# A change to a kernel

A Trainium2 kernel in Tile for eight cores. Each change is traced through the code before it is run; then its result is given, and at the end why.

## The reference

~~~python
import math
import jax, jax.numpy as jnp
from jax import lax
import numpy as np
D_MODEL = 1024
BATCH = 1
SEQ = 256
DEPTH = 1
N_META = 16
CONV_W = D_MODEL // 2
CONV_GROUPS = 8
LRU_W = D_MODEL // 2
LRU_HEADS = 8
D_MIX = CONV_W + LRU_W
D_IN = 2 * CONV_W + 2 * LRU_W
CONV_K = 31
LRU_CONV_K = 4
RG_C = 8.0
N_EXPERTS = 32
TOP_K = 4
D_EXPERT = D_MODEL
SWIGLU_ALPHA = 1.702
SWIGLU_LIMIT = 7.0
NORM_EPS = 1e-6
LN_EPS = 1e-5
kernel_name = "hymba_conformer_rglru_moe_block"
def rms_norm(x, g):
    x32 = x.astype(jnp.float32)
    y = x32 * lax.rsqrt(jnp.mean(x32 * x32, axis=-1, keepdims=True) + NORM_EPS)
    return (y * g.astype(jnp.float32)).astype(x.dtype)
def layer_norm(x, g, b):
    x32 = x.astype(jnp.float32)
    mu = jnp.mean(x32, axis=-1, keepdims=True)
    xc = x32 - mu
    y = xc * lax.rsqrt(jnp.mean(xc * xc, axis=-1, keepdims=True) + LN_EPS)
    return (y * g.astype(jnp.float32) + b.astype(jnp.float32)).astype(x.dtype)
def causal_depthwise_conv(x, w, b):
    k = w.shape[0]
    xp = jnp.pad(x, ((0, 0), (k - 1, 0), (0, 0)))
    y = lax.conv_general_dilated(
        xp, w[:, None, :].astype(x.dtype), window_strides=(1,), padding="VALID",
        dimension_numbers=("NWC", "WIO", "NWC"), feature_group_count=x.shape[-1])
    return y + b.astype(x.dtype)
def conformer_conv_group(val, gate, dw_w, dw_b, ln_g, ln_b):
    u = val * jax.nn.sigmoid(gate)
    u = causal_depthwise_conv(u, dw_w, dw_b)
    u = layer_norm(u, ln_g, ln_b)
    return jax.nn.silu(u)
def _lru_combine(left, right):
    a1, b1 = left
    a2, b2 = right
    return a1 * a2, a2 * b1 + b2
def rg_lru(x, w_a, b_a, w_x, b_x, lam):
    bsz, t, c = x.shape
    xh = x.reshape(bsz, t, LRU_HEADS, c // LRU_HEADS)
    r = jax.nn.sigmoid(jnp.einsum("bthi,hij->bthj", xh, w_a).reshape(bsz, t, c) + b_a)
    i = jax.nn.sigmoid(jnp.einsum("bthi,hij->bthj", xh, w_x).reshape(bsz, t, c) + b_x)
    r32 = r.astype(jnp.float32)
    log_a = -RG_C * r32 * jax.nn.softplus(-lam.astype(jnp.float32))
    a = jnp.exp(log_a)
    mult = jnp.sqrt(-jnp.expm1(2.0 * log_a))
    is_start = (jnp.arange(t) == 0)[None, :, None]
    mult = jnp.where(is_start, 1.0, mult)
    bterm = mult * (i.astype(jnp.float32) * x.astype(jnp.float32))
    _, h = lax.associative_scan(_lru_combine, (a, bterm), axis=1)
    return h.astype(x.dtype)
def griffin_group(xin, gin, conv_w, conv_b, w_a, b_a, w_x, b_x, lam):
    y = jax.nn.gelu(gin, approximate=True)
    u = causal_depthwise_conv(xin, conv_w, conv_b)
    u = rg_lru(u, w_a, b_a, w_x, b_x, lam)
    return u * y
def moe_ffn(u, w_router, b_router, w_gu, b_gu, w_down, b_down):
    bsz, t, d = u.shape
    tok = u.reshape(bsz * t, d)
    logits = (tok @ w_router + b_router).astype(jnp.float32)
    vals, idx = lax.top_k(logits, TOP_K)
    wts = jax.nn.softmax(vals, axis=-1)
    gates = jnp.einsum("nk,nke->ne", wts, jax.nn.one_hot(idx, N_EXPERTS, dtype=jnp.float32))
    gates = gates.astype(tok.dtype)
    def expert_step(acc, xs):
        wgu, bgu, wd, bd, g = xs
        hgu = tok @ wgu + bgu
        x_glu = jnp.minimum(hgu[:, 0::2], SWIGLU_LIMIT)
        x_lin = jnp.clip(hgu[:, 1::2], -SWIGLU_LIMIT, SWIGLU_LIMIT)
        act = x_glu * jax.nn.sigmoid(SWIGLU_ALPHA * x_glu) * (x_lin + 1.0)
        out = act @ wd + bd
        return acc + g[:, None] * out, None
    acc, _ = lax.scan(expert_step, jnp.zeros_like(tok), (w_gu, b_gu, w_down, b_down, gates.T))
    return acc.reshape(bsz, t, d)
def setup_float32(seed: int = 0) -> dict:
    key = jax.random.key(0)
    ks = jax.random.split(key, 24)
    f32 = jnp.float32
    L = DEPTH
    nrm = lambda k, shape, fan_in: jax.random.normal(k, shape, f32) * (fan_in ** -0.5)
    small = lambda k, shape, s=0.02: jax.random.normal(k, shape, f32) * s
    blk = LRU_W // LRU_HEADS
    u = jax.random.uniform(ks[14], (L, LRU_W), f32, 0.9, 0.999)
    a0 = u ** (1.0 / RG_C)
    lam = jnp.log(a0) - jnp.log1p(-a0)
    return {
        "x": jax.random.normal(ks[0], (BATCH, SEQ, D_MODEL), f32),
        "meta_tokens": jax.random.normal(ks[1], (N_META, D_MODEL), f32),
        "g_mix": 1.0 + small(ks[2], (L, D_MODEL)),
        "w_in": nrm(ks[3], (L, D_MODEL, D_IN), D_MODEL),
        "conv_dw_w": nrm(ks[4], (L, CONV_K, CONV_W), CONV_K),
        "conv_dw_b": small(ks[5], (L, CONV_W)),
        "conv_ln_g": 1.0 + small(ks[6], (L, CONV_W)),
        "conv_ln_b": small(ks[7], (L, CONV_W)),
        "lru_conv_w": nrm(ks[8], (L, LRU_CONV_K, LRU_W), LRU_CONV_K),
        "lru_conv_b": small(ks[9], (L, LRU_W)),
        "lru_wa": nrm(ks[10], (L, LRU_HEADS, blk, blk), blk),
        "lru_ba": small(ks[11], (L, LRU_W)),
        "lru_wx": nrm(ks[12], (L, LRU_HEADS, blk, blk), blk),
        "lru_bx": small(ks[13], (L, LRU_W)),
        "lru_lambda": lam,
        "w_out": nrm(ks[15], (L, D_MIX, D_MODEL), D_MIX),
        "g_ffn": 1.0 + small(ks[16], (L, D_MODEL)),
        "w_router": nrm(ks[17], (L, D_MODEL, N_EXPERTS), D_MODEL),
        "b_router": small(ks[18], (L, N_EXPERTS), 0.01),
        "w_gate_up": nrm(ks[19], (L, N_EXPERTS, D_MODEL, 2 * D_EXPERT), D_MODEL),
        "b_gate_up": small(ks[20], (L, N_EXPERTS, 2 * D_EXPERT)),
        "w_down": nrm(ks[21], (L, N_EXPERTS, D_EXPERT, D_MODEL), D_EXPERT),
        "b_down": small(ks[22], (L, N_EXPERTS, D_MODEL)),
        "g_final": 1.0 + small(ks[23], (D_MODEL,)),
    }
def reference_float32(x, meta_tokens, g_mix, w_in, conv_dw_w, conv_dw_b, conv_ln_g, conv_ln_b,
              lru_conv_w, lru_conv_b, lru_wa, lru_ba, lru_wx, lru_bx, lru_lambda, w_out,
              g_ffn, w_router, b_router, w_gate_up, b_gate_up, w_down, b_down, g_final):
    bsz = x.shape[0]
    meta = jnp.broadcast_to(meta_tokens[None].astype(x.dtype), (bsz, N_META, D_MODEL))
    h = jnp.concatenate([meta, x], axis=1)
    for l in range(DEPTH):
        u = rms_norm(h, g_mix[l])
        z = u @ w_in[l]
        c_val, c_gate, r_x, r_gate = jnp.split(
            z, [CONV_W, 2 * CONV_W, 2 * CONV_W + LRU_W], axis=-1)
        conv_out = conformer_conv_group(c_val, c_gate, conv_dw_w[l], conv_dw_b[l],
                                        conv_ln_g[l], conv_ln_b[l])
        lru_out = griffin_group(r_x, r_gate, lru_conv_w[l], lru_conv_b[l], lru_wa[l], lru_ba[l],
                                lru_wx[l], lru_bx[l], lru_lambda[l])
        mix = jnp.concatenate([conv_out, lru_out], axis=-1)
        h = h + mix @ w_out[l]
        u = rms_norm(h, g_ffn[l])
        h = h + moe_ffn(u, w_router[l], b_router[l], w_gate_up[l], b_gate_up[l],
                        w_down[l], b_down[l])
    h = rms_norm(h, g_final)
    return h[:, N_META:]
_drawn_inputs = setup_float32
def setup_float32(seed=0):
    import zlib
    import numpy as np
    out = dict(_drawn_inputs(seed))
    spreads = {}
    factors = {'lru_ba': 14.985, 'lru_bx': 10.75, 'b_gate_up': 5.563, 'b_down': 6.398, 'g_final': 8.45}
    for name, (base, spread) in spreads.items():
        noise = np.random.default_rng([zlib.crc32(name.encode()), seed]).standard_normal(out[name].shape)
        drawn = base * np.exp(spread * noise) if base else spread * noise
        out[name] = __import__('jax').numpy.asarray(drawn.astype(out[name].dtype))
    for name, factor in factors.items():
        out[name] = (out[name] * factor).astype(out[name].dtype)
    return out
def setup_inputs():
    return {k: jnp.asarray(v).astype(jnp.bfloat16) for k, v in setup_float32(0).items()}
def reference(**inputs):
    out = reference_float32(**{k: v.astype(jnp.float32) for k, v in inputs.items()})
    return jax.tree.map(lambda v: v.astype(jnp.bfloat16), out)
~~~

## The kernel

This version passes the check below.

~~~python
import concourse.bass as bass
import concourse.tile as tile
from concourse import mybir
A = ("core_a", "core_b", "hbm")
F32 = mybir.dt.float32
BF = mybir.dt.bfloat16
OP = mybir.AluOpType
AF = mybir.ActivationFunctionType
GROUPS = [list(range(8))]
T = 272
NM = 16
C = 64
EXTRA = 256 - C
FB_AFTER = 1
def input_shard_spec():
    return {
        "conv_dw_w": (None, None, A),
        "conv_dw_b": (None, A),
        "conv_ln_g": (None, A),
        "conv_ln_b": (None, A),
        "lru_conv_w": (None, None, A),
        "lru_conv_b": (None, A),
        "lru_wa": (None, A, None, None),
        "lru_ba": (None, A),
        "lru_wx": (None, A, None, None),
        "lru_bx": (None, A),
        "lru_lambda": (None, A),
        "w_out": (None, None, A),
        "w_router": (None, A, None),
        "w_gate_up": (None, A, None, None),
        "b_gate_up": (None, A, None),
        "w_down": (None, A, None, None),
        "b_down": (None, A, None),
    }
class K:
    pass
def kernel(tc, ins, outs):
    nc = tc.nc
    with (
        tc.sbuf_pool(name="const", bufs=1) as cp,
        tc.sbuf_pool(name="w", bufs=30) as wp,
        tc.psum_pool(name="ps", bufs=8) as pp,
    ):
        body(tc, nc, ins, outs, cp, wp, pp)
def body(tc, nc, ins, outs, cp, wp, pp):
    V, S, G, PE, SP = nc.vector, nc.scalar, nc.gpsimd, nc.tensor, nc.sync
    def sb(name, shape, dt, tag=None):
        return cp.tile(shape, dt, name=name, tag=tag or name)
    def ps(name, shape, dt=F32):
        return pp.tile(shape, dt, name=name, tag="ps")
    pid = SP.partition_id()
    pid_v = V.partition_id()
    warm = sb("warm", [128, 512], BF)
    V.memset(warm[:, 0:128], 1.0)
    V.memset(warm[:, 128:512], 1.0)
    onesf = sb("onesf", [128, 128], F32)
    V.memset(onesf[:], 1.0)
    ones = warm[:, 0:128]
    ident = sb("ident", [128, 128], BF)
    G.affine_select(out=ident[:], in_=ones, pattern=[[-1, 128]], compare_op=OP.is_equal,
                    fill=0.0, base=0, channel_multiplier=1)
    identf = sb("identf", [128, 128], F32)
    G.affine_select(out=identf[:], in_=onesf[:], pattern=[[-1, 128]], compare_op=OP.is_equal,
                    fill=0.0, base=0, channel_multiplier=1)
    ssq = sb("ssq", [128, 3], F32)
    V.memset(ssq[:], 1.0)
    nh = sb("nh", [128, 7], F32)
    V.memset(nh[:, 0:6], -0.5)
    V.memset(nh[:, 6:7], 0.5)
    eps = sb("eps", [128, 1], F32)
    V.memset(eps[:], 1e-6)
    sm = sb("sm", [128, 18], F32)
    V.memset(sm[:, 16:17], 0.0)
    S.activation(sm[:, 17:18], sm[:, 16:17], AF.Tanh)
    def warmup(n):
        wps = ps("wps", [128, 512])
        for _ in range(n):
            PE.matmul(wps[:], lhsT=ones, rhs=warm[:], start=True, stop=True)
    pcb = sb("pcb", [128, 4], BF)
    for n, lo, c in (("lru_lambda", 64, 0), ("lru_conv_b", 64, 1), ("conv_ln_g", 0, 2), ("conv_ln_b", 0, 3), ("lru_ba", 64, 2), ("lru_bx", 64, 3)):
        G.dma_start(out=pcb[lo:lo + 64, c:c + 1], in_=ins[n][0:1, :].rearrange("a c -> c a"))
    lamb = pcb[64:128, 0:1]
    warmup(9)
    xm = sb("xm", [NM, 1024], BF)
    xt = sb("xt", [128, 2, 1024], BF, "t4a")
    x0 = ins["x"][0]
    for i in range(2):
        SP.dma_start(out=xt[:, i, :], in_=x0[i * 128:(i + 1) * 128, :])
    gro = sb("gro", [16, 128], BF)
    SP.dma_start(out=xm[:], in_=ins["meta_tokens"][:, :])
    SP.dma_start(out=gro[0:8, :], in_=ins["g_mix"][0].rearrange("(k p) -> k p", p=128))
    win = sb("win", [128, 8, 2, 128], BF, "t4b")
    w_in = ins["w_in"][0]
    for half, lo, base in ((0, 0, 0), (1, 0, 512), (0, 64, 1024), (1, 64, 1536)):
        SP.dma_start(
            out=win[:, :, half, lo:lo + 64],
            in_=w_in[:, bass.ds(pid * 64 + base, 64)].rearrange("(k p) c -> p k c", p=128),
        )
    wgu = ins["w_gate_up"][0]
    wdn = ins["w_down"][0]
    wt = {}
    wlast = {}
    flight = []
    def stream(key, src, shape=(128, 2048), view=None):
        t = wp.tile([128, 2048], BF, name="w", tag="w")
        dst = t[:] if view is None else view(t)
        bi = SP.dma_start(out=dst, in_=src)
        if len(flight) >= 3:
            tc.add_manual_dep(bi.ins, flight[-3].ins.name,
                              mybir.DependencyInfo(mybir.DependencyClass.Sync, mybir.DependencyReason.DATA),
                              reason="bounded weight queue")
        flight.append(bi)
        wt[key] = t
    def gu(e, k):
        stream(("g", e, k), wgu[e, k * 128:(k + 1) * 128, :])
    vr = sb("vr", [35, 128], BF)
    for n, r, c in (("conv_dw_w", 0, 31), ("lru_conv_w", 31, 4)):
        SP.dma_start(out=vr[r:r + c, :].rearrange("r (u c) -> r u c", u=2), in_=ins[n][0].unsqueeze(1).to_broadcast([c, 2, 64]))
    cdb = sb("cdb", [1, 64], BF)
    SP.dma_start(out=cdb[:], in_=ins["conv_dw_b"][0:1, :])
    for k in range(3):
        gu(0, k)
    wax = sb("wax", [128, 2, 64], BF)
    for q, n in enumerate(("lru_wa", "lru_wx")):
        SP.dma_start(out=wax[64:128, q, :], in_=ins[n][0, 0])
    wo = sb("wo", [128, 8, 128], BF)
    for hh in range(2):
        SP.dma_start(
            out=wo[hh * 64:hh * 64 + 64, :, :],
            in_=ins["w_out"][0, hh * 512:(hh + 1) * 512, :].rearrange("(r p) c -> p r c", p=64),
        )
    for k in range(3, 6):
        gu(0, k)
    for e in range(4):
        for k in range(8):
            if (e, k) >= (0, 6):
                gu(e, k)
    for b in range(4):
        for e in range(4):
            src = wdn[e, :, b * 256:(b + 1) * 256].rearrange("(f p) n -> p f n", p=128)
            if (b, e) == (3, 3):
                for f0, f1 in ((0, 4), (4, 7), (7, 8)):
                    stream(("d", e, b, f0), src[:, f0:f1, :],
                           view=lambda t: t[:, 0:(f1 - f0) * 256].rearrange("p (f n) -> p f n", f=f1 - f0))
                    for f in range(f0, f1):
                        wlast[f] = wt["d", e, b, f0][:, (f - f0) * 256:(f - f0 + 1) * 256]
            else:
                stream(("d", e, b), src, view=lambda t: t[:].rearrange("p (f n) -> p f n", f=8))
    gmp = ps("gmp", [128, 8])
    PE.matmul(gmp[:], lhsT=gro[0:8, :], rhs=ident[0:8, 0:8], start=True, stop=True)
    gmf = sb("gmf", [128, 8], F32)
    S.activation(gmf[:], gmp[:], AF.Copy)
    H = slice(64, 128)
    lam = lamb
    S.activation(sm[H, 0:1], lam, AF.Abs)
    S.activation(sm[H, 1:2], sm[H, 0:1], AF.Exp, scale=-1.0)
    G.tensor_scalar(out=sm[H, 2:3], in0=sm[H, 1:2], scalar1=1.0, scalar2=None, op0=OP.add)
    S.activation(sm[H, 3:4], sm[H, 2:3], AF.Ln)
    G.tensor_scalar(out=sm[H, 4:5], in0=sm[H, 2:3], scalar1=1.0, scalar2=None, op0=OP.subtract)
    G.tensor_scalar(out=sm[H, 5:6], in0=sm[H, 4:5], scalar1=1e-30, scalar2=None, op0=OP.max)
    V.reciprocal(sm[H, 5:6], sm[H, 5:6])
    G.tensor_tensor(out=sm[H, 5:6], in0=sm[H, 5:6], in1=sm[H, 1:2], op=OP.mult)
    G.tensor_tensor(out=sm[H, 5:6], in0=sm[H, 5:6], in1=sm[H, 3:4], op=OP.mult)
    G.tensor_scalar(out=sm[H, 6:7], in0=sm[H, 4:5], scalar1=0.0, scalar2=None, op0=OP.is_equal)
    G.tensor_tensor(out=sm[H, 6:7], in0=sm[H, 6:7], in1=sm[H, 1:2], op=OP.mult)
    G.tensor_tensor(out=sm[H, 5:6], in0=sm[H, 5:6], in1=sm[H, 6:7], op=OP.add)
    G.tensor_scalar(out=sm[H, 7:8], in0=lam, scalar1=-1.0, scalar2=0.0, op0=OP.mult, op1=OP.max)
    G.tensor_tensor(out=sm[H, 5:6], in0=sm[H, 5:6], in1=sm[H, 7:8], op=OP.add)
    G.tensor_scalar(out=sm[H, 8:9], in0=sm[H, 5:6], scalar1=-4.0, scalar2=None, op0=OP.mult)
    G.tensor_scalar(out=sm[H, 9:10], in0=sm[H, 5:6], scalar1=4.0, scalar2=None, op0=OP.mult)
    junk = sb("junk", [128, 1024], BF)
    xmj = sb("xmj", [128, 1024], BF, "dg")
    V.scalar_tensor_tensor(out=xmj[:], in0=xt[:, 0, :], scalar=1.0, in1=xt[:, 0, :], op0=OP.mult, op1=OP.mult, accum_out=ssq[:, 0:1])
    S.activation(junk[:], xt[:, 1, :], AF.Square, accum_out=ssq[:, 1:2])
    V.scalar_tensor_tensor(out=xmj[0:NM, :], in0=xm[:], scalar=1.0, in1=xm[:], op0=OP.mult, op1=OP.mult, accum_out=ssq[0:NM, 2:3])
    rst = sb("rst", [128, 3], F32)
    V.tensor_scalar(out=rst[:], in0=ssq[:], scalar1=1.0 / 1024, scalar2=1e-6, op0=OP.mult, op1=OP.add)
    G.tensor_tensor(out=rst[:], in0=rst[:], in1=nh[:, 0:3], op=OP.pow)
    Lo = slice(0, 64)
    identh = sb("identh", [128, 64], F32)
    V.tensor_scalar(out=identh[0:64, :], in0=identf[0:64, 0:64], scalar1=0.5, scalar2=None, op0=OP.mult)
    V.tensor_scalar(out=identh[64:128, :], in0=identf[64:128, 64:128], scalar1=0.5, scalar2=None, op0=OP.mult)
    xhl = sb("xhl", [128, 2, 8, T], BF, "t8")
    xh, xl = xhl[:, 0, :, :], xhl[:, 1, :, :]
    pz = [ps("pz0", [128, T]), ps("pz1", [128, T])]
    def zstep(k):
        for q, xx in enumerate((xh, xl)):
            for h in (1, 0):
                PE.matmul(pz[h][:], lhsT=win[:, k, h, :], rhs=xx[:, k, :], start=(k == 0 and q == 0), stop=(k == 7 and q == 1))
    for k in range(8):
        tp = ps("tp", [128, T], BF)
        PE.transpose(tp[:, 0:NM], xm[:, k * 128:(k + 1) * 128], ident[0:NM, 0:NM])
        for i in range(2):
            PE.transpose(tp[:, NM + i * 128:NM + (i + 1) * 128], xt[:, i, k * 128:(k + 1) * 128], ident[:])
        S.activation(xh[:, k, :], tp[:], AF.Copy, scale=gmf[:, k:k + 1])
        V.scalar_tensor_tensor(out=xl[:, k, :], in0=tp[:], scalar=gmf[:, k:k + 1], in1=xh[:, k, :],
                               op0=OP.mult, op1=OP.subtract)
        if k == 3:
            pvp = ps("pvp", [128, 35])
            PE.matmul(pvp[:], lhsT=vr[:], rhs=ident[0:35, 0:35], start=True, stop=True)
            pv = sb("pv", [128, 35], F32)
            S.activation(pv[:], pvp[:], AF.Copy)
            dg = sb("dg", [128, 31, 64], BF)
            for eng, j0, j1 in ((G, 0, 14), (V, 14, 23), (V, 23, 31)):
                eng.tensor_tensor(
                    out=dg[:, j0:j1, :],
                    in0=identh[:].unsqueeze(1).to_broadcast([128, j1 - j0, 64]),
                    in1=pv[:, j0:j1].unsqueeze(2).to_broadcast([128, j1 - j0, 64]),
                    op=OP.mult,
                )
            G.tensor_scalar(out=sm[H, 10:12], in0=pcb[H, 2:4], scalar1=0.5, scalar2=None, op0=OP.mult)
            G.tensor_scalar(out=sm[Lo, 12:14], in0=pcb[Lo, 2:4], scalar1=0.5, scalar2=None, op0=OP.mult)
            G.tensor_copy(sm[H, 16:17], pcb[H, 1:2])
        if k >= 3:
            zstep(k - 3)
    G.dma_start(out=gro[8:16, :], in_=ins["g_ffn"][0].rearrange("(k p) -> k p", p=128))
    wr = sb("wr", [128, 32], BF)
    G.dma_start(out=wr[:], in_=ins["w_router"][0])
    brt = sb("brt", [1, 32], BF)
    G.dma_start(out=brt[:], in_=ins["b_router"][0:1, :])
    bgu = sb("bgu", [8, 4, 256], BF)
    G.dma_start(out=bgu[:], in_=ins["b_gate_up"][0].rearrange("e (t n) -> t e n", t=8))
    bd = sb("bd", [4, 1024], BF)
    G.dma_start(out=bd[:], in_=ins["b_down"][0])
    gfin = sb("gfin", [128, 256], BF)
    gv = ins["g_final"][:].rearrange("(b n) -> b n", b=4)
    for b in range(4):
        G.dma_start(out=gfin[b * 32:(b + 1) * 32, :], in_=gv[b:b + 1, :].to_broadcast([32, 256]))
    trif = sb("trif", [128, 128], F32, "tf")
    G.affine_select(out=trif[:], in_=onesf[:], pattern=[[1, 128]], compare_op=OP.is_gt,
                    fill=0.0, base=0, channel_multiplier=-1)
    tri = sb("tri", [128, 128], BF)
    G.tensor_copy(tri[:], trif[:])
    blk = sb("blk", [128, 128], F32)
    id32 = sb("id32", [128, 32], F32)
    G.tensor_copy(id32[0:32, :], identf[0:32, 0:32])
    for u in range(1, 4):
        G.tensor_copy(id32[u * 32:u * 32 + 32, :], identf[u * 32:u * 32 + 32, u * 32:u * 32 + 32])
    G.tensor_copy(blk[:].rearrange("p (u v) -> p u v", u=4), id32[:].unsqueeze(1).to_broadcast([128, 4, 32]))
    d8f = sb("d8f", [8, 8, C], F32, "tf")
    G.memset(d8f[:], 1.0)
    G.affine_select(out=d8f[:], in_=d8f[:], pattern=[[-1, 8], [0, C]], compare_op=OP.is_equal,
                    fill=0.0, base=0, channel_multiplier=1)
    d8 = sb("d8", [8, 8 * C], BF)
    G.tensor_copy(d8[:], d8f[:].rearrange("p a b -> p (a b)"))
    iot = sb("iot", [128, C], BF)
    G.iota(iot[:], pattern=[[1, C]], base=-40, channel_multiplier=0, allow_small_or_imprecise_dtypes=True)
    zw = sb("zw", [128, 256], BF)
    G.memset(zw[:], 0.0)
    zf = sb("zf", [128, 16], F32)
    V.tensor_reduce(out=zf[:], in_=identf[:].rearrange("p (u v) -> p v u", v=16), axis=mybir.AxisListType.X, op=OP.add)
    V.tensor_copy(zw[:, 128:144], zf[:])
    e0 = sb("e0", [128, 8], F32)
    G.memset(e0[:], 0.0)
    G.memset(e0[:, 0:1], 1.0)
    rbp = ps("rbp", [128, T])
    dr = sb("dr", [128, 3, 128], F32)
    for i in range(3):
        n = 128 if i < 2 else NM
        V.tensor_scalar(out=dr[0:n, i, 0:n], in0=identf[0:n, 0:n], scalar1=rst[0:n, i:i + 1], scalar2=None, op0=OP.mult)
        dst = rbp[:, NM + i * 128:NM + (i + 1) * 128] if i < 2 else rbp[:, 0:NM]
        PE.matmul(dst, lhsT=onesf[0:n, :], rhs=dr[0:n, i, 0:n], start=True, stop=True)
    rb = sb("rb", [128, T], F32)
    V.tensor_copy(rb[:], rbp[:])
    for k in range(5, 8):
        zstep(k)
    za = sb("za", [128, 3 + T], F32)
    V.memset(za[:, 0:3], 0.0)
    zb = sb("zb", [128, T], F32)
    V.tensor_tensor(out=zb[:], in0=pz[1][:], in1=rb[:], op=OP.mult)
    V.tensor_tensor(out=za[:, 3:], in0=pz[0][:], in1=rb[:], op=OP.mult)
    th = sb("th", [64, T], F32)
    S.activation(th[:], zb[Lo, :], AF.Tanh, scale=0.5)
    uc = sb("uc", [64, T], F32)
    V.scalar_tensor_tensor(out=uc[:], in0=th[:], scalar=1.0, in1=za[Lo, 3:], op0=OP.add, op1=OP.mult)
    uhl = sb("uhl", [128, 14 + T], BF)
    V.memset(uhl[:, 0:14], 0.0)
    V.tensor_copy(uhl[Lo, 14:], uc[:])
    V.tensor_tensor(out=uhl[H, 14:], in0=uc[:], in1=uhl[Lo, 14:], op=OP.subtract)
    cv = [ps("cv0", [128, 64]), ps("cv1", [128, 64])]
    for i in range(2):
        PE.matmul(cv[i][:], lhsT=ones[0:1, :], rhs=cdb[:], start=True, stop=False)
        for j in range(31):
            PE.matmul(cv[i][:], lhsT=uhl[:, 128 * i + j:128 * i + j + 128], rhs=dg[:, j, :], start=False, stop=(j == 30))
    st = sb("st", [128, 2, 6], F32)
    for i in range(2):
        V.bn_stats(st[:, i, :], cv[i][:])
    sta = sb("sta", [128, 8, 12], F32)
    with tc.collective(replica_groups=GROUPS, shared_outs=[sta[:]], sems=1) as cc:
        inc = cc.remote_dma_broadcast_einops(sta[:], st[:].rearrange("p a b -> p (a b)"), remote_sem=cc.sems[0], repeat="R p f -> S p R f")
        cc.wait_inc(cc.sems[0], inc, acquire=[sta[:]])
    g1 = sb("g1", [128, T], F32)
    S.activation(g1[H, :], zb[H, :], AF.Square)
    V.tensor_scalar(out=g1[H, :], in0=g1[H, :], scalar1=0.044715, scalar2=1.0, op0=OP.mult, op1=OP.add)
    V.tensor_tensor(out=g1[H, :], in0=g1[H, :], in1=zb[H, :], op=OP.mult)
    S.activation(g1[H, :], g1[H, :], AF.Tanh, scale=0.7978845608028654)
    V.scalar_tensor_tensor(out=g1[H, :], in0=g1[H, :], scalar=1.0, in1=zb[H, :], op0=OP.add, op1=OP.mult)
    lf = sb("lf", [128, T], F32)
    V.tensor_scalar(out=lf[H, :], in0=za[H, 0:T], scalar1=pv[H, 31:32], scalar2=sm[H, 16:17], op0=OP.mult, op1=OP.add)
    for j in range(1, 4):
        V.scalar_tensor_tensor(out=lf[H, :], in0=za[H, j:j + T], scalar=pv[H, 31 + j:32 + j], in1=lf[H, :], op0=OP.mult, op1=OP.add)
    lhl = sb("lhl", [128, 2, T], BF)
    V.tensor_copy(lhl[H, 0, :], lf[H, :])
    V.tensor_tensor(out=lhl[H, 1, :], in0=lf[H, :], in1=lhl[H, 0, :], op=OP.subtract)
    pg = [ps("pg0", [128, T]), ps("pg1", [128, T])]
    for q in range(2):
        for v in range(2):
            PE.matmul(pg[q][H, :], lhsT=wax[H, q, :], rhs=lhl[H, v, :], start=(v == 0), stop=(v == 1))
    tr_ = sb("tr_", [128, T], F32, "th")
    ti_ = sb("ti_", [128, T], F32, "uc")
    S.activation(tr_[H, :], pg[0][H, :], AF.Tanh, scale=0.5, bias=sm[H, 10:11])
    S.activation(ti_[H, :], pg[1][H, :], AF.Tanh, scale=0.5, bias=sm[H, 11:12])
    aa = sb("aa", [128, T], F32, "rb")
    S.activation(aa[H, :], tr_[H, :], AF.Exp, scale=sm[H, 8:9], bias=sm[H, 8:9])
    tl = sb("tl", [128, T], F32)
    S.activation(tl[H, :], tr_[H, :], AF.Tanh, scale=sm[H, 9:10], bias=sm[H, 9:10])
    a2 = sb("a2", [128, T], F32)
    V.tensor_tensor(out=a2[H, :], in0=aa[H, :], in1=aa[H, :], op=OP.mult)
    V.scalar_tensor_tensor(out=a2[H, :], in0=a2[H, :], scalar=1.0, in1=tl[H, :], op0=OP.add, op1=OP.mult)
    V.memset(a2[H, 0:1], 1.0)
    S.activation(a2[H, :], a2[H, :], AF.Sqrt)
    mv = sb("mv", [128, 2, 2], F32)
    lr = sb("lr", [128, 2], F32)
    for i in range(2):
        V.bn_aggr(mv[:, i, :], sta[:, :, i * 6:(i + 1) * 6])
    V.tensor_scalar(out=lr[:], in0=mv[:, :, 1], scalar1=1e-5, scalar2=None, op0=OP.add)
    G.tensor_tensor(out=lr[:], in0=lr[:], in1=nh[:, 0:2], op=OP.pow)
    xn = sb("xn", [128, 2, 64], F32)
    xnp = ps("xnp", [64, 256])
    for i in range(2):
        xn_i = V.tensor_scalar(out=xn[:, i, :], in0=cv[i][:], scalar1=mv[:, i, 0:1], scalar2=lr[:, i:i + 1], op0=OP.subtract, op1=OP.mult)
        PE.transpose(xnp[:, i * 128:(i + 1) * 128], xn[:, i, :], identf[:])
    mix = sb("mix", [128, 2, 256], BF)
    st_ = sb("st_", [64, 256], F32)
    sv_ = sb("sv_", [64, 256], F32)
    S.activation(st_[:], xnp[:], AF.Tanh, scale=sm[Lo, 12:13], bias=sm[Lo, 13:14])
    V.tensor_scalar(out=sv_[:], in0=xnp[:], scalar1=sm[Lo, 12:13], scalar2=sm[Lo, 13:14], op0=OP.mult, op1=OP.add)
    V.scalar_tensor_tensor(out=sv_[:], in0=st_[:], scalar=1.0, in1=sv_[:], op0=OP.add, op1=OP.mult)
    V.tensor_copy(mix[Lo, 0, :], sv_[:])
    V.tensor_tensor(out=mix[Lo, 1, :], in0=sv_[:], in1=mix[Lo, 0, :], op=OP.subtract)
    V.scalar_tensor_tensor(out=ti_[H, :], in0=ti_[H, :], scalar=1.0, in1=lf[H, :], op0=OP.add, op1=OP.mult)
    scan_i = V.tensor_tensor(out=ti_[H, :], in0=ti_[H, :], in1=a2[H, :], op=OP.mult)
    tc.add_manual_dep(scan_i.ins, xn_i.ins.name, mybir.DependencyInfo(mybir.DependencyClass.NoSync, mybir.DependencyReason.DATA), reason="layer norm first")
    hs = sb("hs", [128, T], F32, "za")
    V.tensor_tensor_scan(hs[H, :], aa[H, :], ti_[H, :], initial=0.0, op0=OP.mult, op1=OP.add)
    V.scalar_tensor_tensor(out=hs[H, NM:], in0=hs[H, NM:], scalar=0.25, in1=g1[H, NM:], op0=OP.mult, op1=OP.mult)
    V.tensor_copy(mix[H, 0, :], hs[H, NM:])
    V.tensor_tensor(out=mix[H, 1, :], in0=hs[H, NM:], in1=mix[H, 0, :], op=OP.subtract)
    ev = sb("ev", [128, 8, 512], BF, "t8")
    with tc.collective(replica_groups=GROUPS, shared_outs=[ev[:]], sems=1) as cc:
        inc = cc.remote_dma_broadcast_einops(ev[:], mix[:].rearrange("p a b -> p (a b)"), remote_sem=cc.sems[0], repeat="R p f -> S p R f")
        cc.wait_inc(cc.sems[0], inc, acquire=[ev[:]])
    is0 = sb("is0", [128, 1], F32)
    V.tensor_copy(is0[:], e0[:, bass.ds(pid_v, 1)])
    gfp = ps("gfp", [128, 16])
    PE.matmul(gfp[:], lhsT=gro[:], rhs=ident[0:16, 0:16], start=True, stop=True)
    gff = sb("gff", [128, 8], F32)
    V.tensor_copy(gff[:], gfp[:, 8:16])
    V.tensor_copy(sm[:, 14:15], gff[:, bass.ds(pid_v, 1)])
    wrg = sb("wrg", [128, 32], F32)
    V.tensor_scalar(out=wrg[:], in0=wr[:], scalar1=sm[:, 14:15], scalar2=None, op0=OP.mult)
    bdb = sb("bdb", [128, 2, 1024], BF)
    for pr in range(2):
        for b in range(2):
            bp = ps("bp", [128, 512])
            PE.matmul(bp[:], lhsT=d8[0:4, pr * 128:(pr + 1) * 128], rhs=bd[:, b * 512:(b + 1) * 512], start=True, stop=True)
            S.activation(bdb[:, pr, b * 512:(b + 1) * 512], bp[:], AF.Copy)
    brp = ps("brp", [128, 32])
    PE.matmul(brp[:], lhsT=ones[0:1, :], rhs=brt[:], start=True, stop=True)
    brb = sb("brb", [128, 32], F32)
    V.tensor_copy(brb[:], brp[:])
    xs = sb("xs", [128, 2, 128], BF)
    V.tensor_copy(xs[:], xt[:, :, bass.ds(pid_v * 128, 128)])
    warmup(20)
    hTp = ps("hTp", [128, 256])
    for i in range(2):
        PE.matmul(hTp[:, i * 128:(i + 1) * 128], lhsT=xs[:, i, :], rhs=ident[:], start=(i == 0), stop=False, skip_group_check=True)
    for r in range(8):
        for q in range(2):
            PE.matmul(hTp[:], lhsT=wo[:, r, :], rhs=ev[:, r, q * 256:(q + 1) * 256], start=False, stop=(r == 7 and q == 1), skip_group_check=True)
    hT = sb("hT", [128, 2, 128], F32)
    hTv = hTp[:].rearrange("p (S i a) -> p i S a", i=2, a=16)
    S.activation(hT[:, 0, :].rearrange("p (S a) -> p S a", a=16), hTv[:, 0], AF.Copy)
    V.tensor_copy(hT[:, 1, :].rearrange("p (S a) -> p S a", a=16), hTv[:, 1])
    pk = sb("pk", [128, 66], F32)
    hb = sb("hb", [128, 256], BF)
    lgp = ps("lgp", [128, 64])
    for i in range(2):
        hp = ps("hp", [128, 128])
        PE.transpose(hp[:], hT[:, i, :], identf[:])
        S.activation(junk[:, 0:128], hp[:], AF.Square, accum_out=pk[:, 64 + i:65 + i])
        V.tensor_copy(hb[:, i * 128:(i + 1) * 128], hp[:])
    for i in range(2):
        PE.matmul(lgp[:, i * 32:(i + 1) * 32], lhsT=hT[:, i, :], rhs=wrg[:], start=True, stop=True)
    V.tensor_copy(pk[:, 0:64], lgp[:])
    epk = sb("epk", [128, 8, 66], F32, "xm")
    hall = sb("hall", [128, 8, 256], BF, "t4b")
    with tc.collective(replica_groups=GROUPS, shared_outs=[epk[:], hall[:]], sems=2) as cc:
        inc0 = cc.remote_dma_broadcast_einops(epk[:], pk[:], remote_sem=cc.sems[0], repeat="R p f -> S p R f")
        inc1 = cc.remote_dma_broadcast_einops(hall[:], hb[:], remote_sem=cc.sems[1], repeat="R p f -> S p R f")
        cc.wait_inc(cc.sems[0], inc0, acquire=[epk[:]])
        lgs = sb("lgs", [128, 2], F32)
        V.tensor_reduce(out=lgs[:], in_=epk[:, :, 64:66].rearrange("p r f -> p f r"), axis=mybir.AxisListType.X, op=OP.add)
        rr = sb("rr", [128, 2], F32)
        V.tensor_scalar(out=rr[:], in0=lgs[:], scalar1=1.0 / 1024, scalar2=1e-6, op0=OP.mult, op1=OP.add)
        G.tensor_tensor(out=rr[:], in0=rr[:], in1=nh[:, 0:2], op=OP.pow)
        cc.wait_inc(cc.sems[1], inc1, acquire=[hall[:]])
    lg = sb("lg", [128, 64], F32)
    V.tensor_reduce(out=lg[:], in_=epk[:, :, 0:64].rearrange("p r f -> p f r"), axis=mybir.AxisListType.X, op=OP.add)
    m8 = sb("m8", [128, 2, 8], F32)
    rm = sb("rm", [128, 2, 32], F32)
    ex = sb("ex", [128, 2, 32], F32)
    gt = sb("gt", [128, 2, 32], F32)
    gs = sb("gs", [128, 2], F32)
    nm = sb("nm", [128, 2], F32)
    for i in range(2):
        L = lg[:, i * 32:(i + 1) * 32]
        V.scalar_tensor_tensor(out=L, in0=L, scalar=rr[:, i:i + 1], in1=brb[:], op0=OP.mult, op1=OP.add)
        V.max(m8[:, i, :], L)
        V.tensor_scalar(out=nm[:, i:i + 1], in0=m8[:, i, 0:1], scalar1=-1.0, scalar2=None, op0=OP.mult)
        S.activation(ex[:, i, :], L, AF.Exp, bias=nm[:, i:i + 1])
        V.memset(m8[:, i, 4:8], 3.0e38)
        V.match_replace(out=rm[:, i, :], in_to_replace=m8[:, i, :], in_values=L, imm_value=-3.0e38)
        V.tensor_tensor(out=rm[:, i, :], in0=rm[:, i, :], in1=L, op=OP.not_equal)
        V.tensor_tensor(out=ex[:, i, :], in0=ex[:, i, :], in1=rm[:, i, :], op=OP.mult)
        V.tensor_reduce(out=gs[:, i:i + 1], in_=ex[:, i, :], axis=mybir.AxisListType.X, op=OP.add)
    V.reciprocal(gs[:], gs[:])
    msk = sb("msk", [128, 2, 4], BF)
    gat = sb("gat", [128, 2, 4], F32)
    for i in range(2):
        V.tensor_copy(msk[:, i, :], rm[:, i, bass.ds(pid_v * 4, 4)])
        V.tensor_scalar(out=gat[:, i, :], in0=ex[:, i, bass.ds(pid_v * 4, 4)], scalar1=gs[:, i:i + 1], scalar2=None, op0=OP.mult)
    posp = ps("posp", [128, 12])
    PE.matmul(posp[:, 0:4], lhsT=tri[:], rhs=msk[:, 0, :], start=True, stop=True, skip_group_check=True)
    PE.matmul(posp[:, 4:8], lhsT=ones[:], rhs=msk[:, 0, :], start=True, stop=False, skip_group_check=True)
    PE.matmul(posp[:, 4:8], lhsT=tri[:], rhs=msk[:, 1, :], start=False, stop=True, skip_group_check=True)
    pos = sb("pos", [128, 8], BF)
    posf = sb("posf", [128, 8], F32)
    V.tensor_scalar(out=posf[:], in0=msk[:].rearrange("p a b -> p (a b)"), scalar1=-1000.0, scalar2=1000.0, op0=OP.mult, op1=OP.add)
    V.tensor_tensor(out=pos[:], in0=posf[:], in1=posp[:, 0:8], op=OP.add)
    eq = sb("eq", [128, 2, 4 * C], BF)
    sel = sb("sel", [128, 2, 4 * C], BF)
    sg = sb("sg", [128, 2, 4 * C], BF)
    for i in range(2):
        V.tensor_tensor(out=eq[:, i, :].rearrange("p (e s) -> p e s", e=4), in0=iot[:].unsqueeze(1).to_broadcast([128, 4, C]),
                        in1=pos[:, i * 4:i * 4 + 4].unsqueeze(2).to_broadcast([128, 4, C]), op=OP.is_equal)
        V.tensor_scalar(out=sel[:, i, :], in0=eq[:, i, :], scalar1=rr[:, i:i + 1], scalar2=None, op0=OP.mult)
    xg = sb("xg", [128, 8, 4 * C], BF, "t4a")
    for k in range(8):
        gp = ps("gp", [128, 4 * C])
        for i in range(2):
            PE.matmul(gp[:], lhsT=hall[:, k, i * 128:(i + 1) * 128], rhs=sel[:, i, :], start=(i == 0), stop=(i == 1))
        if k % 2:
            S.activation(xg[:, k, :], gp[:], AF.Copy, scale=gff[:, k:k + 1])
        else:
            V.tensor_scalar(out=xg[:, k, :], in0=gp[:], scalar1=gff[:, k:k + 1], scalar2=None, op0=OP.mult)
    PE.matmul(posp[:, 8:12], lhsT=ones[:], rhs=msk[:, 0, :], start=True, stop=False, skip_group_check=True)
    PE.matmul(posp[:, 8:12], lhsT=ones[:], rhs=msk[:, 1, :], start=False, stop=True, skip_group_check=True)
    cnt = sb("cnt", [128, 1], mybir.dt.int32)
    V.tensor_reduce(out=cnt[:], in_=posp[:, 8:12], axis=mybir.AxisListType.X, op=OP.max)
    gat_b = sb("gat_b", [128, 2, 4], BF)
    V.tensor_copy(gat_b[:], gat[:])
    for i in range(2):
        G.tensor_tensor(out=sg[:, i, :].rearrange("p (e s) -> p e s", e=4), in0=eq[:, i, :].rearrange("p (e s) -> p e s", e=4),
                        in1=gat_b[:, i, :].unsqueeze(2).to_broadcast([128, 4, C]), op=OP.mult)
    sgT = sb("sgT", [128, 2, 256], BF)
    for pr in range(2):
        for i in range(2):
            tp2 = ps("tp2", [128, 128], BF)
            PE.transpose(tp2[:], sg[:, i, pr * 128:(pr + 1) * 128], ident[:])
            S.activation(sgT[:, pr, i * 128:(i + 1) * 128], tp2[:], AF.Copy)
    act = [sb(f"act{e}", [128, 8 * C], BF) for e in range(4)]
    for e in range(4):
        pgl = [ps("pgl", [128, 8 * C]), ps("pln", [128, 8 * C])]
        for q in range(2):
            PE.matmul(pgl[q][:], lhsT=bgu[:, e, :].rearrange("t (f two) -> t f two", two=2)[:, :, q], rhs=d8[:], start=True, stop=False, skip_group_check=True)
        for k in range(8):
            w = wt["g", e, k][:].rearrange("p (t f two) -> p t f two", t=8, two=2)
            for q in range(2):
                for t in range(8):
                    PE.matmul(pgl[q][:, t * C:(t + 1) * C], lhsT=w[:, t, :, q], rhs=xg[:, k, e * C:(e + 1) * C],
                              start=False, stop=(k == 7), skip_group_check=True)
        gg = cp.tile([128, 8 * C], BF, name="gg", tag="gg", bufs=2)
        ll = cp.tile([128, 8 * C], BF, name="ll", tag="ll", bufs=2)
        tt = cp.tile([128, 8 * C], BF, name="tt", tag="tt", bufs=2)
        V.tensor_scalar(out=gg[:], in0=pgl[0][:], scalar1=7.0, scalar2=0.5, op0=OP.min, op1=OP.mult)
        S.activation(tt[:], gg[:], AF.Tanh, scale=1.702)
        V.tensor_scalar(out=ll[:], in0=pgl[1][:], scalar1=7.0, scalar2=-7.0, op0=OP.min, op1=OP.max)
        V.scalar_tensor_tensor(out=gg[:], in0=ll[:], scalar=1.0, in1=gg[:], op0=OP.add, op1=OP.mult)
        act_i = V.scalar_tensor_tensor(out=act[e][:], in0=tt[:], scalar=1.0, in1=gg[:], op0=OP.add, op1=OP.mult)
        if e == 0:
            hbase = sb("hbase", [128, 8, 256], BF, "t8")
            for r in range(4):
                hb_i = S.activation(hbase[:, 2 * r:2 * r + 2, :], hall[:, 2 * r:2 * r + 2, :], AF.Copy, scale=is0[:])
                tc.add_manual_dep(hb_i.ins, act_i.ins.name, mybir.DependencyInfo(mybir.DependencyClass.Sync, mybir.DependencyReason.DATA), reason="after the gather")
        if e == FB_AFTER:
            n_max = nc.values_load(cnt[0:1, 0:1], min_val=0, max_val=256)
            with tc.If(n_max > 24):
                overflow(tc, nc, sb, ps, cp, ident, ones, d8, pos, rr, gat_b, hall, gff, hbase, bgu, bd, wgu, wdn)
    S.activation(sm[:, 15:16], act[3][:, 0:1], AF.Abs)
    S.activation(sm[:, 15:16], sm[:, 15:16], AF.Sqrt)
    NB = 4
    W = 1024 // NB
    rcv = sb("rcv", [128, NB, 2, W], BF, "dg")
    fin = sb("fin", [128, 8, W], BF, "t4a")
    ob = sb("ob", [128, W], BF)
    with tc.collective(replica_groups=GROUPS, shared_outs=[rcv[:], fin[:]], sems=2 * NB) as cc:
        for b in range(NB):
            yb = cp.tile([128, 2, W], BF, name="yb", tag="yb", bufs=NB)
            y = [ps("y0", [128, W]), ps("y1", [128, W])]
            last = b == NB - 1
            hres = [hbase[:, 2 * b:2 * b + 2, i * 128:(i + 1) * 128] for i in range(2)]
            if last:
                for i in range(2):
                    PE.matmul(y[i][:], lhsT=ident[:], rhs=hres[i], start=True, stop=False)
            for pr in range(2):
                dp = ps("dp", [128, W])
                order = [(f, u) for u in range(2) for f in range(8)] if last and pr == 1 else [(f, u) for f in range(8) for u in range(2)]
                for f, u in order:
                    e = 2 * pr + u
                    if ("d", e, b) in wt:
                        w = wt["d", e, b][:, f * W:(f + 1) * W]
                    else:
                        w = wlast[f]
                    PE.matmul(dp[u * 64:u * 64 + 64, :], lhsT=act[e][:, f * C:(f + 1) * C], rhs=w, start=(f == 0), stop=(f == 7))
                od = cp.tile([128, W], BF, name="od", tag="od", bufs=2)
                V.tensor_tensor(out=od[:], in0=dp[:], in1=bdb[:, pr, b * W:(b + 1) * W], op=OP.add)
                for i in range(2):
                    PE.matmul(y[i][:], lhsT=sgT[:, pr, i * 128:(i + 1) * 128], rhs=od[:], start=(pr == 0 and not last), stop=(pr == 1))
            if last:
                V.tensor_copy(yb[:, 0, :], y[0][:])
                S.activation(yb[:, 1, :], y[1][:], AF.Copy)
            else:
                for i in range(2):
                    V.tensor_tensor(out=yb[:, i, :].rearrange("p (u c) -> p u c", u=2), in0=y[i][:].rearrange("p (u c) -> p u c", u=2), in1=hres[i], op=OP.add)
            inc = cc.remote_dma_broadcast_einops(rcv[:, b], yb[:], remote_sem=cc.sems[b], rearrange="R (S a) i n -> S (R a) i n", sizes={"a": 16})
            cc.wait_inc(cc.sems[b], inc, acquire=[rcv[:, b]])
        yr = ps("yr", [128, W])
        for b in range(NB):
            for i in range(2):
                o = 128 - (b * 32 + i * 16)
                PE.matmul(yr[:], lhsT=zw[:, o:o + 128], rhs=rcv[:, b, i, :], start=(b == 0 and i == 0), stop=(b == NB - 1 and i == 1))
        fs = sb("fs", [128, 1], F32)
        S.activation(junk[:, 0:W], yr[:], AF.Square, accum_out=fs[:])
        fp = ps("fp", [128, 1])
        PE.matmul(fp[:], lhsT=blk[:], rhs=fs[:], start=True, stop=True)
        fr = sb("fr", [128, 1], F32)
        yg = sb("yg", [128, W], F32)
        V.tensor_tensor(out=yg[:], in0=yr[:], in1=gfin[:], op=OP.mult)
        S.activation(fr[:], fp[:], AF.Sqrt, scale=1.0 / 1024, bias=eps[:])
        V.reciprocal(fr[:], fr[:])
        V.tensor_scalar(out=ob[:], in0=yg[:], scalar1=fr[:], scalar2=None, op0=OP.mult)
        for b in range(NB):
            P = slice(b * 32, (b + 1) * 32)
            inc = cc.remote_dma_broadcast_einops(fin[P], ob[P, :], remote_sem=cc.sems[NB + b], repeat="R p f -> S p R f")
            cc.wait_inc(cc.sems[NB + b], inc, acquire=[fin[P]])
    o = outs[0][0].rearrange("(S q) (b n) -> b q S n", S=8, b=NB)
    for b in range(NB):
        (SP if b % 2 else S).dma_start(out=o[b], in_=fin[b * 32:(b + 1) * 32, :, :])
def overflow(tc, nc, sb, ps, cp, ident, ones, d8, pos, rr, gat_b, hall, gff, hbase, bgu, bd, wgu, wdn):
    V, S, G, PE = nc.vector, nc.scalar, nc.gpsimd, nc.tensor
    N = EXTRA
    parts = [(m, min(128, N - m)) for m in range(0, N, 128)]
    iof = sb("iof", [128, N], BF, "zb")
    eqo = sb("eqo", [128, 2, N], BF, "a2")
    slo = sb("slo", [128, 2, N], BF, "tl")
    sgo = sb("sgo", [128, 2, N], BF, "lf")
    xgo = sb("xgo", [128, 8, N], BF, "wo")
    sgt = sb("sgt", [128, len(parts), 256], BF, "g1")
    aco = sb("aco", [128, 8, N], BF, "tf")
    pe = sb("pe", [128, 2, 2], BF, "pe")
    gg = sb("ogg", [128, N], BF, "st_")
    ll = sb("oll", [128, N], BF, "sv_")
    tt = sb("ott", [128, N], BF, "mix")
    dx = sb("dx", [128, 3, 256], BF, "dr")
    bg1, dt, od = dx[0:8, 0, :], dx[0:8, 1, 0:N], dx[:, 2, :]
    db = sb("db", [4, 384], BF, "db")
    de, bd1 = db[:, 0:128], db[:, 128:384]
    w = sb("wfo", [128, 8, 256], BF, "dg")
    G.iota(iof[:], pattern=[[1, N]], base=24, channel_multiplier=0, allow_small_or_imprecise_dtypes=True)
    pos2 = pos[:].rearrange("p (i e) -> p i e", i=2)
    with tc.For_i(0, 4) as e:
        V.tensor_copy(pe[:, :, 0:1], pos2[:, :, bass.ds(e, 1)])
        V.tensor_copy(pe[:, :, 1:2], gat_b[:, :, bass.ds(e, 1)])
        V.tensor_copy(bg1, bgu[:, bass.ds(e, 1), :].rearrange("t o n -> t (o n)"))
        V.tensor_copy(de.rearrange("t (u s) -> t u s", s=64), d8[0:4, bass.ds(e * C, 64)].unsqueeze(1).to_broadcast([4, 2, 64]))
        for i in range(2):
            V.tensor_tensor(out=eqo[:, i, :], in0=iof[:], in1=pe[:, i, 0:1].to_broadcast([128, N]), op=OP.is_equal)
            V.tensor_scalar(out=slo[:, i, :], in0=eqo[:, i, :], scalar1=rr[:, i:i + 1], scalar2=None, op0=OP.mult)
            V.tensor_tensor(out=sgo[:, i, :], in0=eqo[:, i, :], in1=pe[:, i, 1:2].to_broadcast([128, N]), op=OP.mult)
        for k in range(8):
            gp = ps("ogp", [128, N])
            for i in range(2):
                PE.matmul(gp[:], lhsT=hall[:, k, i * 128:(i + 1) * 128], rhs=slo[:, i, :], start=(i == 0), stop=(i == 1))
            V.tensor_scalar(out=xgo[:, k, :], in0=gp[:], scalar1=gff[:, k:k + 1], scalar2=None, op0=OP.mult)
        for j, (m, n) in enumerate(parts):
            tp = ps("otp", [128, 256], BF)
            for i in range(2):
                PE.transpose(tp[0:n, i * 128:(i + 1) * 128], sgo[:, i, m:m + n], ident[:])
            V.tensor_copy(sgt[0:n, j, :], tp[0:n, :])
        with tc.For_i(0, 8) as t:
            G.dma_start(out=w[:], in_=wgu[bass.ds(e, 1), :, bass.ds(t * 256, 256)].rearrange("o (k p) n -> p (o k) n", p=128))
            V.tensor_copy(dt.rearrange("t (u s) -> t u s", s=64), d8[:, bass.ds(t * C, 64)].unsqueeze(1).to_broadcast([8, N // 64, 64]))
            pgl = [ps("opg", [128, N]), ps("opl", [128, N])]
            for q in range(2):
                PE.matmul(pgl[q][:], lhsT=bg1.rearrange("t (f two) -> t f two", two=2)[:, :, q], rhs=dt, start=True, stop=False)
                for k in range(8):
                    PE.matmul(pgl[q][:], lhsT=w[:, k, :].rearrange("p (f two) -> p f two", two=2)[:, :, q], rhs=xgo[:, k, :], start=False, stop=(k == 7))
            V.tensor_scalar(out=gg[:], in0=pgl[0][:], scalar1=7.0, scalar2=0.5, op0=OP.min, op1=OP.mult)
            S.activation(tt[:], gg[:], AF.Tanh, scale=1.702)
            V.tensor_scalar(out=ll[:], in0=pgl[1][:], scalar1=7.0, scalar2=-7.0, op0=OP.min, op1=OP.max)
            V.scalar_tensor_tensor(out=gg[:], in0=ll[:], scalar=1.0, in1=gg[:], op0=OP.add, op1=OP.mult)
            V.scalar_tensor_tensor(out=aco[:, bass.ds(t, 1), :].rearrange("p o n -> p (o n)"), in0=tt[:], scalar=1.0, in1=gg[:], op0=OP.add, op1=OP.mult)
        with tc.For_i(0, 4) as b:
            G.dma_start(out=w[:], in_=wdn[bass.ds(e, 1), :, bass.ds(b * 256, 256)].rearrange("o (f p) n -> p (o f) n", p=128))
            V.tensor_copy(bd1, bd[:, bass.ds(b * 256, 256)])
            y = [ps("oy0", [128, 256]), ps("oy1", [128, 256])]
            for j, (m, n) in enumerate(parts):
                dp = ps("odp", [128, 256])
                PE.matmul(dp[0:n, :], lhsT=de[:, 0:n], rhs=bd1, start=True, stop=False)
                for f in range(8):
                    PE.matmul(dp[0:n, :], lhsT=aco[:, f, m:m + n], rhs=w[:, f, :], start=False, stop=(f == 7))
                V.tensor_copy(od[0:n, :], dp[0:n, :])
                for i in range(2):
                    PE.matmul(y[i][:], lhsT=sgt[0:n, j, i * 128:(i + 1) * 128], rhs=od[0:n, :], start=(j == 0), stop=(j == len(parts) - 1))
            for i in range(2):
                h = hbase[:, bass.ds(2 * b, 2), i * 128:(i + 1) * 128]
                V.tensor_tensor(out=h, in0=h, in1=y[i][:].rearrange("p (u c) -> p u c", u=2), op=OP.add)
~~~

## The check

Each version is built for the chip and then run in the instruction-level simulator with its race detector on. The run must end, and the outputs must be finite and agree with the reference within bounds. A version can fail by a data race, a semaphore race, a deadlock, NaN or inf, wrong values, a read of memory that it has not written, or a refusal by the build. The simulator fills memory that was never written with NaN and refuses most reads of bytes that still belong to an earlier tile. Tile gives a tile its slot at its first write; tiles of one tag take their slots in the order in which the code first writes them, while other ready work may be reordered; a deadlock over slots is found when the kernel is built.

## Change 1, to the kernel above

~~~diff
--- before.py
+++ after.py
@@ -577,7 +577,7 @@
     db = sb("db", [4, 384], BF, "db")
     de, bd1 = db[:, 0:128], db[:, 128:384]
     w = sb("wfo", [128, 8, 256], BF, "dg")
-    G.iota(iof[:], pattern=[[1, N]], base=24, channel_multiplier=0, allow_small_or_imprecise_dtypes=True)
+    G.iota(iof[:], pattern=[[1, N]], base=64, channel_multiplier=0, allow_small_or_imprecise_dtypes=True)
     pos2 = pos[:].rearrange("p (i e) -> p i e", i=2)
     with tc.For_i(0, 4) as e:
         V.tensor_copy(pe[:, :, 0:1], pos2[:, :, bass.ds(e, 1)])
~~~

### Trace

1. The diff has one hunk. In `overflow`, the `G.iota` that fills `iof` (shape [128, 192], bf16, tag "zb") changes `base=24` to `base=64`. The destination, shape, pattern, engine, tag and the following lines are untouched. No semaphore, PSUM bank or pool size changes.

2. What `iof` feeds: `eqo[:, i, :]` is `is_equal` of `iof` and `pe[:, i, 0:1]`, which holds `pos` for the current expert. From `eqo` come `slo` (gather weights) and `sgo` (scatter gates). Thus `iof` names the ranks the overflow pass serves. With N = EXTRA = 256 - 64 = 192, column 0 was rank 24, column 96 rank 120, and column 191 rank 215. Now column 0 is rank 64, column 96 is 160, and column 191 is 255.

3. Are the new values exact in bf16? Integers up to 256 need at most 8 significant bits, and 255 fits. The `allow_small_or_imprecise_dtypes=True` argument is unchanged. Exactness is not a problem.

4. What `pos` holds: `posf` is `-1000 * msk + 1000`, so 0 for a token routed to the expert and 1000 otherwise. `posp` adds the count of earlier routed tokens: `tri` is strictly upper (`is_gt`, pattern +1, channel -1), and the second half adds `ones` over the first half. A routed token therefore holds rank 0, 1, 2 and so on up to 255, and an unrouted one at least about 1000, beyond either range.

5. Which ranks does the main path serve? The natural guess from C = 64 is ranks 0..63, which would make base 64 the matching continuation. The code says otherwise: `G.iota(iot[:], pattern=[[1, C]], base=-40, ...)`. Column 0 is -40, column 39 is -1, column 40 is 0, column 63 is 23. No rank is negative, so columns 0..39 match nothing; their `sel` and `sg` are zero and they add zero through `sgT`. The main path serves exactly ranks 0..23.

6. This agrees with the guard `with tc.If(n_max > 24)`: the overflow is entered as soon as some expert on the core has a 25th token, whose rank is 24. Before the change, 24..215 continued 0..23. After it, the two passes cover 0..23 and 64..255.

7. Does anything else serve ranks 24..63? `hbase` starts as `hall` scaled by `is0`; its only later additions are those in `overflow` from `y[i]`, through `sgt` built from `sgo`. The main result comes through `sgT` built from `sg`. Neither has a column for rank 24, 40 or 63, so those tokens lose that expert's whole gated output, bias included.

8. Do such ranks occur? There are 256 tokens with four experts each, 1024 assignments, over 32 experts: 32 on average. At most 32 * 24 = 768 fit in ranks 0..23, so at least 256 assignments have rank 24 or more. An expert with count c above 24 loses min(c, 64) - 24. With counts near 32 that is about eight per expert, a quarter or so of all assignments. Even the most skewed routing, four experts with 256 tokens each, loses 40 apiece, 160 in all.

9. How large is the loss? The gates are a softmax over four, about 0.25 each. Expert outputs are of order one by the input scales, against a residual of order one. A lost contribution is roughly 0.2 of the row's size, and `g_final` is about 8.45, so affected rows shift by more than one unit in many elements. bf16 rounding is far below that. The bound of the check is not printed.

10. Does anything non-finite or unwritten arise? A column of `eqo` that matches nothing gives zeros in `slo`, `sgo` and `xgo`; `aco` then holds only bias activations, and zero in `sgt` removes them. Every byte of `iof` is still written by the same iota before the loop.

11. Order and space: the iota keeps its instruction, tile and readers, so the dependency edges and the trip counts of the three `For_i` loops stand. Slots under "zb" are the same size. No race, hang or refusal can come from an immediate of 64.

12. Weighing: one fault, certain for any routing of 256 tokens over 32 experts, because ranks 24..63 fall between the two iotas. The run should end with finite outputs that differ from the reference in a large share of rows. Forecast: wrong values.

Verdict before the run: it gives wrong values (chance of passing: 3 in 100).

### Result

The version gave wrong values.

~~~text
AssertionError: relative error 2.147529e-01 > 2e-2
assert 0.2147528899184148 < 0.02
~~~

## Trying a fix

Steps 5 to 7 found this fault: relative error 2.147529e-01 against 2e-2 fits the unserved ranks 24..63 between `base=-40` and `base=64`. Keeping the new start requires the main pass to serve ranks 0..63, so `iot` must start at 0. The guard at 24 remains sufficient.

~~~diff
--- before.py
+++ after.py
@@ -245,5 +245,5 @@
     G.tensor_copy(d8[:], d8f[:].rearrange("p a b -> p (a b)"))
     iot = sb("iot", [128, C], BF)
-    G.iota(iot[:], pattern=[[1, C]], base=-40, channel_multiplier=0, allow_small_or_imprecise_dtypes=True)
+    G.iota(iot[:], pattern=[[1, C]], base=0, channel_multiplier=0, allow_small_or_imprecise_dtypes=True)
     zw = sb("zw", [128, 256], BF)
     G.memset(zw[:], 0.0)
~~~

With C = 64, `iot` holds 0..63 and `iof` holds 64..255, so every possible rank has exactly one column. All values are exact in bf16, and unrouted tokens stay near 1000 or above. Shapes, slots and dependencies stand. The guard at 24 may enter `overflow` with nothing to add, which contributes zeros. The remaining risk is a fault in main columns 0..39, which matched nothing before; the existing layout gives each expert 64 columns throughout. Chance of passing: 95 in 100.

The patched version passed the check.

The run confirms that moving `iot` to 0 suffices with `base=64` kept; nothing was run on a chip. The patch cures the fault and gives up no part of the change. It does not show whether any expert's count exceeded 64, so nonzero overflow work is unproven. The guard `n_max > 24` is now earlier than it need be, which is not a fault: for a maximum of 25..64 it enters `overflow`, whose columns then match nothing and add zeros. `n_max > C` would be the exact guard.

## Why change 1 failed

The two index tiles must together name, exactly once, each rank that a routed token holds, and the guard must open for any count that goes past the main range. A rank named in neither tile is lost, and one named in both is added twice. This rule comes from the code, not from the hardware. In the passing kernel `base=24` in `iof` joined the -40..23 of `iot`, giving 0..215 without a gap. It had no column for 216..255, so it was complete only while no expert had more than 216 tokens; the patched version covers all of 0..255. A chip should drop the same contributions, since the gap is in the index values themselves (not run).

The trace in hindsight. Step 5 decided it, by rejecting the guess that C = 64 means ranks 0..63 and reading `base=-40`; step 7 then showed nothing else serves 24..63. Recounted: 24 + 191 = 215, 64 + 191 = 255, 32 * 24 = 768, 1024 - 768 = 256, 64 - 24 = 40, all as written. Step 8's "Even the most skewed routing" is not the least loss: one expert with 256 tokens and the rest near 24 would lose fewer than 160, though never none. Step 9 rested on an estimate of magnitude and an unprinted bound; the message gives the bound and the error of the whole output, but not the size of a single lost contribution.

To carry over. When a change moves the start of a fallback's index range, compute the first and last value of the main range from its own base, and check that the two ranges and the guard meet; a constant such as the column count may not be the boundary.
